# A change to a kernel

A Trainium2 kernel in Tile. Each change is traced through the code before it is run; then its result is given, and at the end why.

## The inputs

From the reference program:

~~~python
D_MODEL = 1024
BATCH = 1
SEQ = 1024
DEPTH = 1
GRID_W = 64
CTX_LEN = 256
D_POOL = 1024
POOL_GROUPS = 4
POOL_WINDOWS = (2, 4, 8, 16)
POOL_GW = D_POOL // POOL_GROUPS
D_LRU = 1024
LRU_BLOCKS = 8
LRU_BW = D_LRU // LRU_BLOCKS
LRU_CONV_W = 4
LRU_C = 8.0
D_FF = 3 * D_MODEL
FFN_CONV_W = 3
N_MOD = 6
EPS = 1e-6
D_IN = D_POOL + 2 * D_LRU + 2 * D_MODEL
SPLITS = (D_POOL, D_POOL + D_LRU, D_POOL + 2 * D_LRU, D_POOL + 2 * D_LRU + D_MODEL)
kernel_name = 'hybrid_pool_rglru_convffn_dit_block'
_drawn_inputs = setup_inputs
def setup_inputs(seed: int = 0) -> dict:
    key = jax.random.key(seed)
    ks = jax.random.split(key, 32)
    f32 = jnp.float32
    def nrm(k, shape, scale):
        return jax.random.normal(k, shape, f32) * scale
    p_lam = jax.random.uniform(ks[19], (DEPTH, 2, D_LRU), f32, 0.9, 0.999)
    return {
        'x': nrm(ks[0], (BATCH, SEQ, D_MODEL), 1.0),
        'c': nrm(ks[1], (BATCH, D_MODEL), 1.0),
        'ctx': nrm(ks[2], (BATCH, CTX_LEN, D_MODEL), 1.0),
        'c_ctx': nrm(ks[3], (D_MODEL,), 1.0),
        'w_mod': nrm(ks[4], (DEPTH, D_MODEL, N_MOD * D_MODEL), D_MODEL ** -0.5),
        'b_mod': nrm(ks[5], (DEPTH, N_MOD * D_MODEL), 0.01),
        'g_pre_mix': 1.0 + nrm(ks[6], (DEPTH, D_MODEL), 0.05),
        'g_post_mix': 1.0 + nrm(ks[7], (DEPTH, D_MODEL), 0.05),
        'g_pre_ffn': 1.0 + nrm(ks[8], (DEPTH, D_MODEL), 0.05),
        'g_post_ffn': 1.0 + nrm(ks[9], (DEPTH, D_MODEL), 0.05),
        'w_in': nrm(ks[10], (DEPTH, D_MODEL, D_IN), D_MODEL ** -0.5),
        'pool_w': nrm(ks[11], (DEPTH, POOL_GROUPS, POOL_GW, POOL_GW), POOL_GW ** -0.5),
        'pool_scale': 1.0 + nrm(ks[12], (DEPTH, D_POOL), 0.1),
        'lru_conv_w': nrm(ks[13], (DEPTH, LRU_CONV_W, D_LRU), LRU_CONV_W ** -0.5),
        'lru_conv_b': nrm(ks[14], (DEPTH, D_LRU), 0.01),
        'lru_wa': nrm(ks[15], (DEPTH, 2, LRU_BLOCKS, LRU_BW, LRU_BW), LRU_BW ** -0.5),
        'lru_ba': nrm(ks[16], (DEPTH, 2, D_LRU), 0.01),
        'lru_wx': nrm(ks[17], (DEPTH, 2, LRU_BLOCKS, LRU_BW, LRU_BW), LRU_BW ** -0.5),
        'lru_bx': nrm(ks[18], (DEPTH, 2, D_LRU), 0.01),
        'lru_lambda': jnp.log(p_lam) - jnp.log1p(-p_lam),
        'w_proj_pool': nrm(ks[20], (DEPTH, D_POOL, D_MODEL), D_POOL ** -0.5),
        'w_proj_lru': nrm(ks[21], (DEPTH, D_LRU, D_MODEL), D_LRU ** -0.5),
        'w_out': nrm(ks[22], (DEPTH, D_MODEL, D_MODEL), D_MODEL ** -0.5),
        'w_up': nrm(ks[23], (DEPTH, D_MODEL, 2 * D_FF), D_MODEL ** -0.5),
        'ffn_conv_w': nrm(ks[24], (DEPTH, FFN_CONV_W, FFN_CONV_W, 1, D_FF), 1.0 / FFN_CONV_W),
        'ffn_conv_b': nrm(ks[25], (DEPTH, D_FF), 0.01),
        'w_down': nrm(ks[26], (DEPTH, D_FF, D_MODEL), D_FF ** -0.5),
    }
def setup_inputs(seed=0):
    import zlib
    import numpy as np
    out = dict(_drawn_inputs(seed))
    spreads = {}
    factors = {'ctx': 22.851,
     'b_mod': 3.164,
     'lru_conv_b': 6.088,
     'lru_ba': 64.0,
     'lru_bx': 39.628,
     'ffn_conv_b': 8.0}
    for name, (base, spread) in spreads.items():
        noise = np.random.default_rng([zlib.crc32(name.encode()), seed]).standard_normal(out[name].shape)
        drawn = base * np.exp(spread * noise) if base else spread * noise
        out[name] = __import__('jax').numpy.asarray(drawn.astype(out[name].dtype))
    for name, factor in factors.items():
        out[name] = (out[name] * factor).astype(out[name].dtype)
    return out
~~~

## The kernel

This version passes the check below.

~~~python
from contextlib import ExitStack
import concourse.bass as bass
import concourse.tile as tile
from concourse import mybir
from concourse.masks import make_identity
from concourse._compat import with_exitstack
F32 = mybir.dt.float32
F32R = mybir.dt.float32r
AF = mybir.ActivationFunctionType
ALU = mybir.AluOpType
PSUM = bass.MemoryType.PSUM
D = 1024
SEQ = 1024
CTX = 256
P = 128
KT = 8
ROWS = 16
COLS = 64
NF = 24
NB = 8
WINDOWS = (2, 4, 8, 16)
EPS = 1e-6
SX = SEQ + CTX
_VEC_PARTS = [
    ("b_mod", 16), ("g_pre_mix", 8), ("pool_scale", 8), ("lru_conv_w", 32), ("lru_conv_b", 8),
    ("lru_ba", 16), ("lru_bx", 16), ("lam", 16), ("ffn_conv_w", 216), ("ffn_conv_b", 24), ("cc", 16),
]
VOFF = {}
_o = 0
for _n, _w in _VEC_PARTS:
    VOFF[_n] = _o
    _o += _w
NV = _o
@with_exitstack
def block_kernel(ctx: ExitStack, tc: tile.TileContext, x, cx, vecs, rowv, icnt, w_mod1, w_mod, w_in, pool_w,
                 lru_w, w_pp, w_pl, w_out, w_up, w_down, out):
    nc = tc.nc
    V, A, G, T = nc.vector, nc.scalar, nc.gpsimd, nc.tensor
    cpool = ctx.enter_context(tc.tile_pool(name="cpool", bufs=1))
    gpool = ctx.enter_context(tc.tile_pool(name="gpool", bufs=1))
    small = ctx.enter_context(tc.tile_pool(name="small", bufs=1))
    H = lambda name: gpool.tile([P, 2, KT, 2, 512], F32R, name=name, tag="H")
    vec = cpool.tile([P, NV], F32, name="vec")
    nc.sync.dma_start(vec, vecs)
    def vcol(name, i, n=1):
        return vec[:, VOFF[name] + i:VOFF[name] + i + n]
    ident = cpool.tile([P, P], F32, name="ident")
    make_identity(nc, ident)
    yl_d = tc.dram_tile([KT, P, 2, SEQ], F32, name="yl_d")
    yp_d = tc.dram_tile([KT, P, 2, SEQ], F32, name="yp_d")
    sg_d = tc.dram_tile([KT, P, 2, SEQ], F32, name="sg_d")
    gl_d = tc.dram_tile([KT, P, SEQ], F32, name="gl_d")
    m_d = tc.dram_tile([KT, P, 2, SEQ], F32, name="m_d")
    x1_d = tc.dram_tile([SEQ, D], F32, name="x1_d")
    row_d = tc.dram_tile([4, D], F32, name="row_d")
    nm = [0]
    def uid(s):
        nm[0] += 1
        return f"{s}{nm[0]}"
    def f32(ap):
        return ap.bitcast(F32)
    def split(hi, lo, src):
        A.copy(hi, src)
        V.tensor_sub(lo, src, f32(hi))
    def load_w(src, n=1024, tag="whl", bufs=3, pool=None):
        raw = gpool.tile([P, n], F32, name=uid("raw"), tag="raw", bufs=3)
        nc.sync.dma_start(raw, src)
        w = (pool or gpool).tile([P, 2, n], F32R, name=uid("whl"), tag=tag, bufs=bufs)
        split(w[:, 0, :], w[:, 1, :], raw)
        return w
    def rstd_of(ss, n):
        nb = 3 if n == 1 else 1
        ms = small.tile([P, n], F32, name=uid("ms"), tag=f"ms{n}", bufs=nb)
        V.tensor_scalar(ms, ss, 1.0 / D, EPS, op0=ALU.mult, op1=ALU.add)
        y = small.tile([P, n], F32, name=uid("rs"), tag=f"rs{n}", bufs=nb)
        A.activation(y, ms, AF.Sqrt)
        V.reciprocal(y, y)
        q = small.tile([P, n], F32, name=uid("q"), tag=f"q{n}", bufs=nb)
        V.tensor_mul(q, y, y)
        V.tensor_mul(q, q, ms)
        V.tensor_scalar(q, q, -0.5, 1.5, op0=ALU.mult, op1=ALU.add)
        V.tensor_mul(y, y, q)
        return y
    cs = cpool.tile([P, KT, 2], F32, name="cs")
    ccv = vcol("cc", 0, 16).rearrange("p (k s) -> p k s", s=2)
    S1 = cpool.tile([P, KT, 2], F32, name="S1")
    B1 = cpool.tile([P, KT, 2], F32, name="B1")
    n4 = cpool.tile([P, 16], F32, name="n4")
    p4 = cpool.tile([P, 16], F32, name="p4")
    n8 = cpool.tile([P, 16], F32, name="n8")
    hba = vcol("lru_ba", 0, 32)
    def normed_rows(src, tok_tile, dst, junk, pt_tile, n_tok):
        tiles = []
        ss = small.tile([P, n_tok], F32, name=uid("ss"), tag=f"ss{n_tok}")
        for j in range(n_tok):
            xs = tok_tile()
            nc.sync.dma_start(xs, src[j * P:(j + 1) * P, :])
            A.activation(junk(), xs.rearrange("p (a b) -> p a b", b=512), AF.Square, accum_out=ss[:, j:j + 1])
            tiles.append(xs)
        r = rstd_of(ss, n_tok)
        for j, xs in enumerate(tiles):
            V.tensor_scalar(xs, xs, r[:, j:j + 1], None, op0=ALU.mult)
            for a in range(2):
                pt = pt_tile()
                for k in range(4):
                    T.transpose(pt[:, k, :], xs[:, (4 * a + k) * P:(4 * a + k + 1) * P], ident)
                cp = A.copy if a == 0 else V.tensor_copy
                cp(dst[:, 4 * a:4 * a + 4, j * P:(j + 1) * P], pt)
    def modulate(dst_hi, dst_lo, src, k, which):
        A.activation(dst_hi, src, AF.Identity, scale=S1[:, k, which:which + 1], bias=B1[:, k, which:which + 1])
        G.tensor_scalar(src, src, S1[:, k, which:which + 1], B1[:, k, which:which + 1],
                        op0=ALU.mult, op1=ALU.add)
        V.tensor_sub(dst_lo, src, f32(dst_hi))
    hx = H("hx")
    zctx = tc.tile_pool(name="zc", bufs=1, reuse_waits="tile")
    zc = zctx.__enter__()
    hc = [zc.tile([P, KT, CTX], F32R, name=f"hc{i}", tag=f"hc{i}") for i in range(2)]
    p1ctx = tc.tile_pool(name="z1p", bufs=3, space=PSUM, reuse_waits="tile")
    pp = p1ctx.__enter__()
    pt_tile = lambda: pp.tile([P, 4, P], F32, name=uid("pt"), tag="py", bufs=2)
    with tc.tile_pool(name="z0", bufs=1, reuse_waits="tile") as zp:
        sg = small.tile([P, 16], F32, name="sgc", tag="t16")
        A.activation(sg, vcol("cc", 0, 16), AF.Sigmoid)
        V.tensor_mul(cs, ccv, sg.rearrange("p (k s) -> p k s", s=2))
        csr = zp.tile([P, 2, KT, 2], F32R, name="csr", tag="csr")
        split(csr[:, 0], csr[:, 1], cs)
        xT = [zp.tile([P, KT, 512], F32, name=f"xT{h}", tag=f"xT{h}") for h in range(2)]
        w4 = lambda: zp.tile([P, 1024], F32, name=uid("w4"), tag="w4", bufs=7)
        junk = lambda: hx[:, 1, 0:2, 0, :]
        bm = vcol("b_mod", 0, 16)
        pre = []
        def mod_block(j):
            mt = pp.tile([P, 512], F32, name=uid("mt"), tag="py", bufs=2)
            for a in range(2):
                wm = w4()
                nc.sync.dma_start(wm, w_mod1[j, a])
                wmr = zp.tile([P, 2, 1024], F32R, name=uid("wmr"), tag="wmr", bufs=3)
                split(wmr[:, 0, :], wmr[:, 1, :], wm)
                for kk in range(4):
                    for i, (ci, wi) in enumerate(((0, 0), (0, 1), (1, 0))):
                        T.matmul(mt[0:2, 0:256], csr[:, ci, 4 * a + kk, :], wmr[:, wi, kk * 256:(kk + 1) * 256],
                                 start=(a == 0 and kk == 0 and i == 0), stop=(a == 1 and kk == 3 and i == 2))
            msb = zp.tile([2, 256], F32, name=uid("msb"), tag="msb", bufs=2)
            V.tensor_copy(msb, mt[0:2, 0:256])
            for a in range(2):
                T.transpose(mt[:, 256 + 2 * a:258 + 2 * a], msb[:, a * P:(a + 1) * P], ident[0:2, 0:2])
            V.tensor_scalar(B1[:, j, :], mt[:, 256:258], bm[:, j:j + 1], None, op0=ALU.add)
            V.tensor_scalar(S1[:, j, :], mt[:, 258:260], bm[:, 8 + j:9 + j], 1.0, op0=ALU.add, op1=ALU.add)
            V.tensor_scalar(S1[:, j, :], S1[:, j, :], vcol("g_pre_mix", j), None, op0=ALU.mult)
        def mod_x(h, k):
            modulate(hx[:, h, k, 0, :], hx[:, h, k, 1, :], xT[h][:, k, :], k, 0)
        X0, XJ, WJ = 2, 7, 2
        for j in range(KT):
            if j == X0:
                normed_rows(x[0:512, :], w4, xT[0], junk, pt_tile, 4)
                for k in range(j):
                    mod_x(0, k)
            if j == XJ:
                normed_rows(x[512:1024, :], w4, xT[1], junk, pt_tile, 4)
                for k in range(j):
                    mod_x(1, k)
            mod_block(j)
            if j >= X0:
                mod_x(0, j)
            if j >= XJ:
                mod_x(1, j)
            if j == WJ:
                pre = [load_w(w_in[u]) for u in (6, 22, 30)]
    def unit_mm(ps, w, act, n_act=2, extra=None, half_outer=False):
        wv = w.rearrange("p h (k c) -> p h k c", c=P)
        if half_outer:
            for h in range(n_act):
                for k in range(KT):
                    for i, (wi, ai) in enumerate(((0, 0), (0, 1), (1, 0))):
                        T.matmul(ps[:, h * 512:(h + 1) * 512], wv[:, wi, k, :], act(h, k, ai),
                                 start=(k == 0 and i == 0), stop=(k == KT - 1 and i == 2))
            return
        for k in range(KT):
            for i, (wi, ai) in enumerate(((0, 0), (0, 1), (1, 0))):
                st, sp = (k == 0 and i == 0), (k == KT - 1 and i == 2)
                for h in range(n_act):
                    T.matmul(ps[:, h * 512:(h + 1) * 512], wv[:, wi, k, :], act(h, k, ai), start=st, stop=sp)
                if extra is not None:
                    T.matmul(extra[0], wv[:, wi, k, :], extra[1](k, ai), start=st, stop=sp)
    hx_act = lambda h, k, i: hx[:, h, k, i, :]
    ones = cpool.tile([P, P], F32, name="ones")
    G.memset(ones, 1.0)
    def mod_steps(zp, pp, rng, nbuf):
        def row(i):
            t = gpool.tile([1, D], F32, name=uid("rowb"), tag="raw", bufs=3)
            nc.sync.dma_start(t, rowv[i:i + 1, :])
            return t
        for j in rng:
            acc = zp.tile([P, D], F32, name=uid("acc"), tag="acc", bufs=1)
            for k in range(KT):
                raw = gpool.tile([P, D], F32, name=uid("rawm"), tag="raw", bufs=3)
                nc.sync.dma_start(raw, w_mod[k * P:(k + 1) * P, j * D:(j + 1) * D])
                if k == 0:
                    V.tensor_scalar(acc, raw, cs[:, k, 0:1], None, op0=ALU.mult)
                else:
                    V.scalar_tensor_tensor(acc, raw, cs[:, k, 0:1], acc, op0=ALU.mult, op1=ALU.add)
                yield
            ps = pp.tile([P, SEQ], F32, name=uid("pm"), tag="pu", bufs=nbuf)
            for h in range(2):
                T.matmul(ps[:, h * 512:(h + 1) * 512], ones, acc[:, h * 512:(h + 1) * 512],
                         start=True, stop=True)
            o = acc[0:1, :]
            V.tensor_add(o, ps[0:1, :], row(j))
            if j == 0:
                V.tensor_mul(o, o, row(4))
            elif j == 2:
                V.scalar_tensor_tensor(o, o, 1.0, row(5), op0=ALU.add, op1=ALU.mult)
            elif j == 3:
                V.tensor_mul(o, o, row(6))
            G.dma_start(row_d[j:j + 1, :], o)
            yield
    def some(gen, n):
        for _ in range(n):
            next(gen, None)
    with tc.tile_pool(name="z1", bufs=1, reuse_waits="tile") as zp:
        n_unit = [0]
        mods = mod_steps(zp, pp, (0, 1), 3)
        wload = lambda u: pre.pop(0) if pre else load_w(w_in[u])
        def gate_unit(which, c):
            w = wload(24 + 8 * which + c)
            ps = pp.tile([P, SEQ], F32, name=uid("pg"), tag="pu")
            unit_mm(ps, w, hx_act)
            s = zp.tile([P, SEQ], F32, name=uid("sg"), tag="sg", bufs=2)
            A.activation(s, ps, AF.Tanh, scale=0.5)
            G.dma_start(sg_d[c, :, which, :], s)
        for g in (3, 2, 1, 0):
            w = WINDOWS[g]
            inv = None
            ds = []
            for ci in range(2):
                c = 2 * g + ci
                wt = wload(c)
                ps = pp.tile([P, SEQ], F32, name=uid("pu"), tag="pu")
                n_unit[0] += 1
                unit_mm(ps, wt, hx_act, half_outer=n_unit[0] <= 2)
                pr = w // 2
                nr = ROWS + w - 1
                up = zp.tile([P, nr, COLS], F32, name=uid("up"), tag="up", bufs=2)
                G.memset(up[:, 0:pr, :], 0.0)
                if nr > pr + ROWS:
                    G.memset(up[:, pr + ROWS:nr, :], 0.0)
                A.copy(up[:, pr:pr + ROWS, :], ps.rearrange("p (r w) -> p r w", w=COLS))
                if inv is None:
                    inv = zp.tile([P, SEQ], F32, name=uid("inv"), tag="inv")
                    nc.sync.dma_start(inv, icnt[g:g + 1, :].to_broadcast([P, SEQ]))
                    praw = zp.tile([P, 512], F32, name=uid("praw"), tag="praw")
                    nc.sync.dma_start(praw, pool_w[g])
                    pw = zp.tile([P, 2, 512], F32R, name=uid("pw"), tag="pw", bufs=1)
                    split(pw[:, 0, :], pw[:, 1, :], praw)
                    pw = pw.rearrange("p h (o k c) -> p h o k c", o=2, k=2)
                ncl = COLS + w - 1
                q = zp.tile([P, ROWS, ncl], F32, name=uid("q"), tag="q", bufs=2)
                G.memset(q[:, :, 0:pr], 0.0)
                if ncl > pr + COLS:
                    G.memset(q[:, :, pr + COLS:ncl], 0.0)
                xa = zp.tile([P, 2048], F32, name=uid("xa"), tag="xa", bufs=2)
                cur, n, step = up, nr, 1
                while step < w:
                    n -= step
                    if 2 * step == w:
                        dst = q[:, :, pr:pr + COLS]
                    else:
                        dst = xa[:, 0:n * COLS].rearrange("p (r w) -> p r w", w=COLS)
                    V.tensor_add(dst, cur[:, 0:n, :], cur[:, step:step + n, :])
                    cur, step = dst, 2 * step
                n, step = ncl, 1
                xv = xa[:, 0:SEQ].rearrange("p (r w) -> p r w", w=COLS)
                while step < w:
                    n -= step
                    dst = xv if 2 * step == w else q[:, :, 0:n]
                    V.tensor_add(dst, q[:, :, 0:n], q[:, :, step:step + n])
                    step *= 2
                V.tensor_mul(xa[:, 0:SEQ], xa[:, 0:SEQ], inv)
                V.tensor_sub(xv, xv, up[:, pr:pr + ROWS, :])
                d = zp.tile([P, 2, SEQ], F32R, name=uid("d"), tag="d", bufs=2)
                split(d[:, 0, :], d[:, 1, :], xa[:, 0:SEQ])
                ds.append(d)
                wu = wload(16 + c)
                pu = pp.tile([P, SEQ], F32, name=uid("pu"), tag="pu")
                unit_mm(pu, wu, hx_act, half_outer=n_unit[0] <= 2)
                gl = zp.tile([P, SEQ], F32, name=uid("gl"), tag="sg", bufs=2)
                A.activation(gl, pu, AF.Gelu_apprx_tanh)
                G.dma_start(gl_d[c], gl)
                if g == 3:
                    gate_unit(0, c)
                else:
                    some(mods, 3)
            for o in range(2):
                c = 2 * g + o
                yp = zp.tile([P, 2, SEQ], F32R, name=uid("yp"), tag="yp", bufs=1)
                for h in range(2):
                    hs = slice(h * 512, (h + 1) * 512)
                    ps = pp.tile([P, 512], F32, name=uid("pw"), tag="py", bufs=2)
                    for k in range(2):
                        for i, (wi, ai) in enumerate(((0, 0), (0, 1), (1, 0))):
                            T.matmul(ps, pw[:, wi, o, k, :], ds[k][:, ai, hs],
                                     start=(k == 0 and i == 0), stop=(k == 1 and i == 2))
                    A.activation(yp[:, 0, hs], ps, AF.Copy, scale=vcol("pool_scale", c))
                    V.scalar_tensor_tensor(yp[:, 1, hs], ps, vcol("pool_scale", c), f32(yp[:, 0, hs]),
                                           op0=ALU.mult, op1=ALU.subtract)
                G.dma_start(yp_d[c], f32(yp))
            if g == 3:
                xcT = zp.tile([P, KT, CTX], F32, name="xcT", tag="xa", bufs=2)
                normed_rows(cx, lambda: zp.tile([P, D], F32, name=uid("xs"), tag="sg", bufs=2), xcT,
                            lambda: pp.tile([P, 2, 512], F32, name=uid("jk"), tag="pu"), pt_tile, 2)
                for k in range(KT):
                    modulate(hc[0][:, k, :], hc[1][:, k, :], xcT[:, k, :], k, 1)
    lam = vcol("lam", 0, 16)
    tt = lambda s: small.tile([P, 16], F32, name=uid(s), tag=s, bufs=1)
    e = tt("sp_e")
    V.tensor_scalar(e, lam, -1.0, None, op0=ALU.mult)
    V.tensor_tensor(e, e, lam, op=ALU.min)
    A.activation(e, e, AF.Exp)
    u1 = tt("sp_u")
    V.tensor_scalar(u1, e, 1.0, None, op0=ALU.add)
    l1 = tt("sp_l")
    A.activation(l1, u1, AF.Ln)
    V.tensor_scalar(u1, u1, -1.0, None, op0=ALU.add)
    eq = tt("sp_q")
    V.tensor_scalar(eq, u1, 0.0, None, op0=ALU.is_equal)
    V.tensor_add(u1, u1, eq)
    V.reciprocal(u1, u1)
    V.tensor_mul(l1, l1, u1)
    V.tensor_add(l1, l1, eq)
    V.tensor_mul(l1, l1, e)
    V.tensor_scalar(u1, lam, -1.0, 0.0, op0=ALU.mult, op1=ALU.max)
    V.tensor_add(l1, l1, u1)
    V.tensor_scalar(p4, l1, 4.0, None, op0=ALU.mult)
    V.tensor_scalar(n4, l1, -4.0, None, op0=ALU.mult)
    V.tensor_scalar(n8, l1, -8.0, None, op0=ALU.mult)
    V.tensor_scalar(hba, hba, 0.5, None, op0=ALU.mult)
    p1ctx.__exit__(None, None, None)
    with tc.tile_pool(name="z2", bufs=1, reuse_waits="tile") as zp, \
            tc.tile_pool(name="z2p", bufs=1, space=PSUM, reuse_waits="tile") as pp:
        hc_act = lambda k, i: hc[i][:, k, :]
        def gate_unit(which, c):
            w = load_w(w_in[24 + 8 * which + c])
            ps = pp.tile([P, SEQ], F32, name=uid("pg"), tag="pu", bufs=2)
            unit_mm(ps, w, hx_act)
            s = zp.tile([P, SEQ], F32, name=uid("sg"), tag="sg", bufs=2)
            A.activation(s, ps, AF.Tanh, scale=0.5)
            G.dma_start(sg_d[c, :, which, :], s)
        LC = SEQ
        def lru_in(c):
            xp = zp.tile([P, 2, SX], F32R, name=uid("xp"), tag="xp", bufs=1)
            xc = zp.tile([P, SX], F32, name=uid("xc"), tag="xc", bufs=2)
            wt = load_w(w_in[8 + c])
            wg = load_w(lru_w[c], 512, tag="wg", bufs=1, pool=zp).rearrange("p h (m c) -> p h m c", c=P)
            ps = pp.tile([P, SEQ], F32, name=uid("pu"), tag="pu", bufs=2)
            pc = pp.tile([P, CTX], F32, name=uid("pc"), tag="pcu")
            unit_mm(ps, wt, hx_act, extra=(pc, hc_act))
            cw = lambda j: vcol("lru_conv_w", j * 8 + c)
            for o, n, p in ((0, SEQ, ps), (LC, CTX, pc)):
                A.activation(xc[:, o:o + n], p, AF.Identity, scale=cw(2), bias=vcol("lru_conv_b", c))
                for j, s in ((0, 2), (1, 1)):
                    V.scalar_tensor_tensor(xc[:, o + s:o + n], p[:, 0:n - s], cw(j), xc[:, o + s:o + n],
                                           op0=ALU.mult, op1=ALU.add)
                V.scalar_tensor_tensor(xc[:, o:o + n - 1], p[:, 1:n], cw(3), xc[:, o:o + n - 1],
                                       op0=ALU.mult, op1=ALU.add)
            split(xp[:, 0, :], xp[:, 1, :], xc)
            return xp, xc, wg
        def lru_scan(c, xp, xc, wg):
            th2 = zp.tile([P, 2, SX], F32, name=uid("th"), tag="th", bufs=1)
            rs, is_ = [], []
            for d in range(2):
                for m, boff, tag in ((d, 0, "r"), (2 + d, 16, "i")):
                    alt = c == KT - 1 and m != d
                    pg = pp.tile([P, SEQ], F32, name=uid("pg"), tag="pu" if alt else "pg", bufs=2 if alt else 1)
                    pgc = pp.tile([P, CTX], F32, name=uid("pc"), tag="pcu" if alt else "pc")
                    for i, (wi, ai) in enumerate(((0, 0), (0, 1), (1, 0))):
                        for h in range(2):
                            T.matmul(pg[:, h * 512:(h + 1) * 512], wg[:, wi, m, :],
                                     xp[:, ai, h * 512:(h + 1) * 512], start=(i == 0), stop=(i == 2))
                        T.matmul(pgc, wg[:, wi, m, :], xp[:, ai, LC:SX], start=(i == 0), stop=(i == 2))
                    t = zp.tile([P, SX], F32, name=uid(tag), tag=tag, bufs=3 if tag == "i" else 2)
                    bc = hba[:, boff + d * 8 + c:boff + d * 8 + c + 1]
                    A.activation(t[:, 0:SEQ], pg, AF.Tanh, scale=0.5, bias=bc)
                    A.activation(t[:, LC:SX], pgc, AF.Tanh, scale=0.5, bias=bc)
                    (rs if tag == "r" else is_).append(t)
                r, i_ = rs[d], is_[d]
                cv = lambda t: t[:, d * 8 + c:d * 8 + c + 1]
                V.scalar_tensor_tensor(i_, i_, 1.0, xc, op0=ALU.add, op1=ALU.mult)
                th = th2[:, d, :]
                A.activation(th, r, AF.Tanh, scale=cv(p4), bias=cv(p4))
                A.activation(r, r, AF.Exp, scale=cv(n4), bias=cv(n4))
                a2 = zp.tile([P, SX], F32, name=uid("a2"), tag="a2", bufs=1)
                G.tensor_mul(a2, r, r)
                V.scalar_tensor_tensor(th, a2, 1.0, th, op0=ALU.add, op1=ALU.mult)
            A.activation(th2, th2, AF.Sqrt, scale=0.25)
            for d in range(2):
                r, i_, th = rs[d], is_[d], th2[:, d, :]
                V.tensor_mul(th, th, i_)
                if d == 0:
                    V.tensor_tensor_scan(i_[:, LC:SX], r[:, LC:SX], th[:, LC:SX], 0.0, op0=ALU.mult, op1=ALU.add)
                    V.tensor_tensor_scan(i_[:, 0:SEQ], r[:, 0:SEQ], th[:, 0:SEQ], i_[:, SX - 1:SX],
                                         op0=ALU.mult, op1=ALU.add)
                else:
                    rv = lambda t, a, b: t[:, a:b][:, ::-1]
                    V.tensor_tensor_scan(rv(i_, LC, SX), rv(r, LC, SX), rv(th, LC, SX), 0.0,
                                         op0=ALU.mult, op1=ALU.add)
                    V.tensor_tensor_scan(rv(i_, 0, SEQ), rv(r, 0, SEQ), rv(th, 0, SEQ), i_[:, LC:LC + 1],
                                         op0=ALU.mult, op1=ALU.add)
            gl = zp.tile([P, SEQ], F32, name=uid("gl"), tag="gl", bufs=1)
            nc.sync.dma_start(gl, gl_d[c])
            y = is_[0][:, 0:SEQ]
            V.tensor_add(y, y, is_[1][:, 0:SEQ])
            V.tensor_mul(y, y, gl)
            yl = zp.tile([P, 2, SEQ], F32R, name=uid("yl"), tag="ylp")
            split(yl[:, 0, :], yl[:, 1, :], y)
            G.dma_start(yl_d[c], f32(yl))
        gq = [(0, c) for c in range(6)] + [(1, c) for c in range(KT)]
        mods = mod_steps(zp, pp, (2, 3), 2)
        cur = lru_in(0)
        for c in range(KT):
            some(mods, 3)
            nxt = lru_in(c + 1) if c + 1 < KT else None
            lru_scan(c, *cur)
            cur = nxt
            if len(gq) > 6:
                gate_unit(*gq.pop(0))
    zctx.__exit__(None, None, None)
    pq = ctx.enter_context(tc.tile_pool(name="pq", bufs=1, space=PSUM, reuse_waits="tile"))
    def pbank(tag, shape=None):
        return pq.tile(shape or [P, D], F32, name=uid("p" + tag), tag=tag, bufs=2 if tag == "b" else 1)
    with tc.tile_pool(name="pj", bufs=1, reuse_waits="tile") as zp:
        yps = []
        for c in range(KT):
            t = zp.tile([P, 2, SEQ], F32R, name=uid("yps"), tag="big", bufs=8)
            G.dma_start(t, yp_d[c])
            yps.append(t)
        for j, (which, c) in enumerate(gq):
            w = load_w(w_in[24 + 8 * which + c])
            ps = pbank("bbcdbb"[j])
            unit_mm(ps, w, hx_act)
            s = zp.tile([P, SEQ], F32, name=uid("sg"), tag="mq", bufs=2)
            A.activation(s, ps, AF.Tanh, scale=0.5)
            G.dma_start(sg_d[c, :, which, :], s)
        hy = H("hy")
        for c in range(KT):
            for i in range(2):
                G.dma_start(hy[:, :, c, i, :], yl_d[c, :, i, :].rearrange("p (h t) -> p h t", h=2))
        mps = {}
        def sg_load(which, c):
            s = zp.tile([P, SEQ], F32, name=uid("sgp"), tag="sgp", bufs=5)
            nc.sync.dma_start(s, sg_d[c, :, which, :])
            return s
        def pp_unit(c):
            s = sg_load(0, c)
            w = load_w(w_pp[c])
            ps = pbank("cd"[c % 2])
            unit_mm(ps, w, lambda h, k, i: yps[k][:, i, h * 512:(h + 1) * 512])
            V.scalar_tensor_tensor(s, s, 1.0, ps, op0=ALU.add, op1=ALU.mult)
            mps[c] = s
        def pl_unit(c):
            mp = mps.pop(c)
            s = sg_load(1, c)
            w = load_w(w_pl[c])
            ps = pbank("b")
            unit_mm(ps, w, lambda h, k, i: hy[:, h, k, i, :])
            V.scalar_tensor_tensor(s, s, 1.0, ps, op0=ALU.add, op1=ALU.mult)
            V.tensor_add(s, s, mp)
            mh = zp.tile([P, SEQ], F32R, name=uid("mh"), tag="mq", bufs=2)
            ml = zp.tile([P, SEQ], F32R, name=uid("ml"), tag="mq", bufs=2)
            A.activation(mh, s, AF.Copy, scale=0.5)
            V.scalar_tensor_tensor(ml, s, 0.5, f32(mh), op0=ALU.mult, op1=ALU.subtract)
            G.dma_start(m_d[c, :, 0, :], f32(mh))
            G.dma_start(m_d[c, :, 1, :], f32(ml))
            return mh, ml
        wo = []
        for c in range(4):
            pp_unit(c)
        for c in range(KT):
            m_last = pl_unit(c)
            if c < 4:
                pp_unit(c + 4)
            if c >= 4 and c < 6:
                for k in range(4 * c - 16, 4 * c - 12):
                    wo.append(load_w(w_out[k * P:(k + 1) * P, :], tag="big", bufs=8, pool=zp))
        bcs = []
        for j in range(3):
            t = zp.tile([P, D], F32, name=f"bc{j}", tag=f"bc{j}")
            nc.sync.dma_start(t, row_d[j:j + 1, :].to_broadcast([P, D]))
            bcs.append(t)
        ga1g, B2, S2 = bcs
        h2 = H("h2")
        for t in range(8):
            mh = [zp.tile([P, KT, P], F32R, name=uid("mH"), tag="sgp", bufs=5) for i in range(2)]
            nl = KT - 1 if t < 2 else KT
            for i in range(2):
                G.dma_start(mh[i][:, 0:nl, :], m_d[0:nl, :, i, t * P:(t + 1) * P].rearrange("c p s -> p c s"))
                if t < 2:
                    V.tensor_copy(mh[i][:, nl, :], f32(m_last[i][:, t * P:(t + 1) * P]))
            ps = pbank("b")
            for k in range(KT):
                for i, (ai, wi) in enumerate(((0, 0), (0, 1), (1, 0))):
                    for h in range(2):
                        T.matmul(ps[:, h * 512:(h + 1) * 512], mh[ai][:, k, :], wo[k][:, wi, h * 512:(h + 1) * 512],
                                 start=(k == 0 and i == 0), stop=(k == KT - 1 and i == 2))
            xr = gpool.tile([P, D], F32, name=uid("xr"), tag="raw", bufs=3)
            nc.sync.dma_start(xr, x[t * P:(t + 1) * P, :])
            xo = zp.tile([P, D], F32, name=uid("xo"), tag="mq", bufs=2)
            ss = small.tile([P, 1], F32, name=uid("ss"), tag="ss1", bufs=3)
            A.activation(xo, ps, AF.Square, accum_out=ss)
            r = rstd_of(ss, 1)
            V.scalar_tensor_tensor(xo, ps, r[:, 0:1], ga1g, op0=ALU.mult, op1=ALU.mult)
            V.tensor_add(xr, xr, xo)
            G.dma_start(x1_d[t * P:(t + 1) * P, :], xr)
            ss = small.tile([P, 1], F32, name=uid("ss"), tag="ss1", bufs=3)
            A.activation(xo, xr, AF.Square, accum_out=ss)
            r = rstd_of(ss, 1)
            V.scalar_tensor_tensor(xo, xr, r[:, 0:1], S2, op0=ALU.mult, op1=ALU.mult)
            V.tensor_add(xo, xo, B2)
            pt = pbank("c", [P, KT, P])
            for k in range(KT):
                T.transpose(pt[:, k, :], xo[:, k * P:(k + 1) * P], ident)
            hs_, o = t // 4, (t % 4) * P
            A.copy(h2[:, hs_, :, 0, o:o + P], pt)
            V.tensor_sub(h2[:, hs_, :, 1, o:o + P], pt, f32(h2[:, hs_, :, 0, o:o + P]))
    with tc.tile_pool(name="ff", bufs=1, reuse_waits="tile") as zp:
        facc = [zp.tile([P, D], F32, name=f"facc{t}", tag=f"facc{t}") for t in range(8)]
        gu = {}
        def up_unit(f):
            wgt = load_w(w_up[f])
            pg = pbank("b" if f == 0 else "c")
            wu = load_w(w_up[NF + f])
            pu = pbank("d")
            act = lambda h, k, i: h2[:, h, k, i, :]
            def half(ps, w, h):
                wv = w.rearrange("p h (k c) -> p h k c", c=P)
                for k in range(KT):
                    for i, (wi, ai) in enumerate(((0, 0), (0, 1), (1, 0))):
                        T.matmul(ps[:, h * 512:(h + 1) * 512], wv[:, wi, k, :], act(h, k, ai),
                                 start=(k == 0 and i == 0), stop=(k == KT - 1 and i == 2))
            if f == 0:
                half(pg, wgt, 0)
                half(pu, wu, 0)
                half(pg, wgt, 1)
                half(pu, wu, 1)
            else:
                unit_mm(pg, wgt, act)
                unit_mm(pu, wu, act)
            gc = zp.tile([P, 2, SEQ], F32, name=uid("gc"), tag="gc", bufs=3)
            cw = lambda i, j: vcol("ffn_conv_w", (i * 3 + j) * NF + f)
            A.copy(gc[:, 0, :], pg)
            A.activation(gc[:, 1, :], pg, AF.Identity, scale=cw(1, 1), bias=vcol("ffn_conv_b", f))
            gv = gc[:, 0, :].rearrange("p (r w) -> p r w", w=COLS)
            cv = gc[:, 1, :].rearrange("p (r w) -> p r w", w=COLS)
            for i in range(3):
                for j in range(3):
                    if i == 1 and j == 1:
                        continue
                    dr, dc = i - 1, j - 1
                    r0, r1 = max(0, -dr), ROWS - max(0, dr)
                    c0, c1 = max(0, -dc), COLS - max(0, dc)
                    o = cv[:, r0:r1, c0:c1]
                    V.scalar_tensor_tensor(o, gv[:, r0 + dr:r1 + dr, c0 + dc:c1 + dc], cw(i, j), o,
                                           op0=ALU.mult, op1=ALU.add)
            A.activation(gc[:, 0, :], gc[:, 1, :], AF.Gelu_apprx_tanh)
            V.tensor_mul(gc[:, 1, :], gc[:, 0, :], pu)
            g2 = zp.tile([P, 2, SEQ], F32R, name=uid("gu"), tag="gu", bufs=4)
            split(g2[:, 0, :], g2[:, 1, :], gc[:, 1, :])
            gu[f] = g2
        def down(fs):
            ws = [load_w(w_down[f * P:(f + 1) * P, :], tag="wd", bufs=2, pool=zp) for f in fs]
            first, last = fs[0] == 0, fs[-1] == NF - 1
            ga = None
            if last:
                ga = zp.tile([P, D], F32, name="ga2g", tag="gc", bufs=3)
                nc.sync.dma_start(ga, row_d[3:4, :].to_broadcast([P, D]))
                xrs = []
                for q in range(3):
                    t2 = gpool.tile([P, 2, D], F32, name=uid("xr"), tag="whl", bufs=3)
                    nc.sync.dma_start(t2, x1_d[2 * q * P:2 * (q + 1) * P, :].rearrange("(a p) d -> p a d", p=P))
                    xrs += [t2[:, 0, :], t2[:, 1, :]]
                for t in (6, 7):
                    t1 = gpool.tile([P, D], F32, name=uid("xr"), tag="raw", bufs=3)
                    nc.sync.dma_start(t1, x1_d[t * P:(t + 1) * P, :])
                    xrs.append(t1)
            for t in range(8):
                ps = pbank("b")
                n = 3 * len(fs)
                for q, f in enumerate(fs):
                    for i, (ai, wi) in enumerate(((0, 0), (0, 1), (1, 0))):
                        for h in range(2):
                            T.matmul(ps[:, h * 512:(h + 1) * 512], gu[f][:, ai, t * P:(t + 1) * P],
                                     ws[q][:, wi, h * 512:(h + 1) * 512],
                                     start=(q == 0 and i == 0), stop=(q * 3 + i == n - 1))
                if first:
                    A.copy(facc[t], ps)
                    continue
                V.tensor_add(facc[t], facc[t], ps)
                if last:
                    xr = xrs[t]
                    ss = small.tile([P, 1], F32, name=uid("ss"), tag="ss1", bufs=3)
                    jk = zp.tile([P, D], F32, name=uid("jk"), tag="gc", bufs=3)
                    A.activation(jk, facc[t], AF.Square, accum_out=ss)
                    r = rstd_of(ss, 1)
                    V.scalar_tensor_tensor(facc[t], facc[t], r[:, 0:1], ga, op0=ALU.mult, op1=ALU.mult)
                    (V if t == 7 else G).tensor_add(xr, xr, facc[t])
                    nc.sync.dma_start(out[t * P:(t + 1) * P, :], xr)
        for f in range(NF):
            up_unit(f)
            if f % 2 == 1 and f >= 3:
                down((f - 3, f - 2))
        down((NF - 2, NF - 1))
_ORDER = ["x", "cx", "vecs", "rowv", "icnt", "w_mod1", "w_mod", "w_in", "pool_w", "lru_w", "w_pp", "w_pl",
          "w_out", "w_up", "w_down"]
def _layout(inputs):
    import numpy as np
    a = {k: np.asarray(v) for k, v in inputs.items()}
    def units(w):
        n = w.shape[1] // P
        return np.ascontiguousarray(w.reshape(KT, P, n, P).transpose(2, 1, 0, 3).reshape(n, P, KT * P))
    def cols(v):
        v = v.reshape(-1, P)
        return v.T
    parts = {
        "b_mod": cols(a["b_mod"][0][:2 * D]),
        "g_pre_mix": cols(a["g_pre_mix"][0]),
        "pool_scale": cols(a["pool_scale"][0]),
        "lru_conv_w": cols(a["lru_conv_w"][0]),
        "lru_conv_b": cols(a["lru_conv_b"][0]),
        "lru_ba": cols(a["lru_ba"][0]),
        "lru_bx": cols(a["lru_bx"][0]),
        "lam": cols(a["lru_lambda"][0]),
        "ffn_conv_w": cols(a["ffn_conv_w"][0]),
        "ffn_conv_b": cols(a["ffn_conv_b"][0]),
        "cc": np.stack([a["c"][0].reshape(KT, P), a["c_ctx"].reshape(KT, P)], axis=2).transpose(1, 0, 2).reshape(P, 16),
    }
    vecs = np.ascontiguousarray(np.concatenate([parts[n] for n, _ in _VEC_PARTS], axis=1))
    rowv = np.ascontiguousarray(np.stack(
        [a["b_mod"][0][(2 + j) * D:(3 + j) * D] for j in range(4)]
        + [a["g_post_mix"][0], a["g_pre_ffn"][0], a["g_post_ffn"][0]]))
    icnt = np.zeros((4, SEQ), np.float32)
    for g, w in enumerate(WINDOWS):
        def cnt(n):
            p = np.arange(n)
            return np.clip(p + w - w // 2, 0, n) - np.clip(p - w // 2, 0, n)
        icnt[g] = (1.0 / (cnt(ROWS)[:, None] * cnt(COLS)[None, :])).reshape(-1).astype(np.float32)
    wm1 = np.ascontiguousarray(
        a["w_mod"][0][:, :2 * D].reshape(2, 4, P, 2, KT, P).transpose(4, 0, 2, 1, 3, 5).reshape(KT, 2, P, 1024))
    pw = a["pool_w"][0].reshape(4, 2, P, 2, P).transpose(0, 2, 3, 1, 4).reshape(4, P, 512)
    wa, wx = a["lru_wa"][0], a["lru_wx"][0]
    lw = np.stack([wa[0], wa[1], wx[0], wx[1]], axis=2).reshape(NB, P, 512)
    return {
        "x": np.ascontiguousarray(a["x"][0]), "cx": np.ascontiguousarray(a["ctx"][0]),
        "vecs": vecs, "rowv": rowv, "icnt": icnt,
        "w_mod1": wm1, "w_mod": np.ascontiguousarray(a["w_mod"][0][:, 2 * D:]), "w_in": units(a["w_in"][0]),
        "pool_w": np.ascontiguousarray(pw), "lru_w": np.ascontiguousarray(lw),
        "w_pp": units(a["w_proj_pool"][0]), "w_pl": units(a["w_proj_lru"][0]),
        "w_out": np.ascontiguousarray(a["w_out"][0]), "w_up": units(a["w_up"][0]),
        "w_down": np.ascontiguousarray(a["w_down"][0]),
    }
def kernel(**inputs):
    import numpy as np
    import concourse.bacc as _bacc
    from concourse.bass_utils import run_bass_kernel_spmd as _run
    nc = _bacc.Bacc("TRN2", target_bir_lowering=False, num_devices=1)
    data = _layout(inputs)
    arrays, args = {}, []
    for name in _ORDER:
        arr = data[name]
        arrays[f"in_{name}_dram"] = arr
        args.append(nc.dram_tensor(f"in_{name}_dram", arr.shape, mybir.dt.from_np(arr.dtype), kind="ExternalInput").ap())
    args.append(nc.dram_tensor("out_0_dram", (SEQ, D), F32, kind="ExternalOutput").ap())
    with tile.TileContext(nc) as tc:
        block_kernel(tc, *args)
    r = _run(nc, [arrays], core_ids=[0])
    return np.asarray(r.results[0]["out_0_dram"]).reshape(1, SEQ, D)
~~~

## The check

Each version is built for the chip and then run in the instruction-level simulator with its race detector on. The run must end, and the outputs must be finite and agree with the reference within bounds. A version can fail by a data race, a semaphore race, a deadlock, NaN or inf, wrong values, a read of memory that it has not written, or a refusal by the build. The simulator fills memory that was never written with NaN and refuses most reads of bytes that still belong to an earlier tile. Tile gives a tile its slot at its first write; tiles of one tag take their slots in the order in which the code first writes them, while other ready work may be reordered; a deadlock over slots is found when the kernel is built.

## Change 1, to the kernel above

~~~diff
--- before.py
+++ after.py
@@ -428,6 +428,7 @@
     def pbank(tag, shape=None):
         return pq.tile(shape or [P, D], F32, name=uid("p" + tag), tag=tag, bufs=2 if tag == "b" else 1)
     with tc.tile_pool(name="pj", bufs=1, reuse_waits="tile") as zp:
+        NSG, NMQ = 5, 2
         yps = []
         for c in range(KT):
             t = zp.tile([P, 2, SEQ], F32R, name=uid("yps"), tag="big", bufs=8)
@@ -437,7 +438,7 @@
             w = load_w(w_in[24 + 8 * which + c])
             ps = pbank("bbcdbb"[j])
             unit_mm(ps, w, hx_act)
-            s = zp.tile([P, SEQ], F32, name=uid("sg"), tag="mq", bufs=2)
+            s = zp.tile([P, SEQ], F32, name=uid("sg"), tag="mq", bufs=NMQ)
             A.activation(s, ps, AF.Tanh, scale=0.5)
             G.dma_start(sg_d[c, :, which, :], s)
         hy = H("hy")
@@ -446,7 +447,7 @@
                 G.dma_start(hy[:, :, c, i, :], yl_d[c, :, i, :].rearrange("p (h t) -> p h t", h=2))
         mps = {}
         def sg_load(which, c):
-            s = zp.tile([P, SEQ], F32, name=uid("sgp"), tag="sgp", bufs=5)
+            s = zp.tile([P, SEQ], F32, name=uid("sgp"), tag="sgp", bufs=NSG)
             nc.sync.dma_start(s, sg_d[c, :, which, :])
             return s
         def pp_unit(c):
@@ -464,8 +465,8 @@
             unit_mm(ps, w, lambda h, k, i: hy[:, h, k, i, :])
             V.scalar_tensor_tensor(s, s, 1.0, ps, op0=ALU.add, op1=ALU.mult)
             V.tensor_add(s, s, mp)
-            mh = zp.tile([P, SEQ], F32R, name=uid("mh"), tag="mq", bufs=2)
-            ml = zp.tile([P, SEQ], F32R, name=uid("ml"), tag="mq", bufs=2)
+            mh = zp.tile([P, SEQ], F32R, name=uid("mh"), tag="mq", bufs=NMQ)
+            ml = zp.tile([P, SEQ], F32R, name=uid("ml"), tag="mq", bufs=NMQ)
             A.activation(mh, s, AF.Copy, scale=0.5)
             V.scalar_tensor_tensor(ml, s, 0.5, f32(mh), op0=ALU.mult, op1=ALU.subtract)
             G.dma_start(m_d[c, :, 0, :], f32(mh))
@@ -488,8 +489,17 @@
             bcs.append(t)
         ga1g, B2, S2 = bcs
         h2 = H("h2")
+        xos = []
+        def h2_tile(t, after):
+            pt = pbank("c", [P, KT, P])
+            with tc.issue_after(after.ins):
+                for k in range(KT):
+                    T.transpose(pt[:, k, :], xos[t][:, k * P:(k + 1) * P], ident)
+            hs_, o = t // 4, (t % 4) * P
+            A.copy(h2[:, hs_, :, 0, o:o + P], pt)
+            V.tensor_sub(h2[:, hs_, :, 1, o:o + P], pt, f32(h2[:, hs_, :, 0, o:o + P]))
         for t in range(8):
-            mh = [zp.tile([P, KT, P], F32R, name=uid("mH"), tag="sgp", bufs=5) for i in range(2)]
+            mh = [zp.tile([P, KT, P], F32R, name=uid("mH"), tag="sgp", bufs=NSG) for i in range(2)]
             nl = KT - 1 if t < 2 else KT
             for i in range(2):
                 G.dma_start(mh[i][:, 0:nl, :], m_d[0:nl, :, i, t * P:(t + 1) * P].rearrange("c p s -> p c s"))
@@ -499,11 +509,11 @@
             for k in range(KT):
                 for i, (ai, wi) in enumerate(((0, 0), (0, 1), (1, 0))):
                     for h in range(2):
-                        T.matmul(ps[:, h * 512:(h + 1) * 512], mh[ai][:, k, :], wo[k][:, wi, h * 512:(h + 1) * 512],
+                        mm = T.matmul(ps[:, h * 512:(h + 1) * 512], mh[ai][:, k, :], wo[k][:, wi, h * 512:(h + 1) * 512],
                                  start=(k == 0 and i == 0), stop=(k == KT - 1 and i == 2))
             xr = gpool.tile([P, D], F32, name=uid("xr"), tag="raw", bufs=3)
             nc.sync.dma_start(xr, x[t * P:(t + 1) * P, :])
-            xo = zp.tile([P, D], F32, name=uid("xo"), tag="mq", bufs=2)
+            xo = zp.tile([P, D], F32, name=uid("xo"), tag="mq", bufs=NMQ)
             ss = small.tile([P, 1], F32, name=uid("ss"), tag="ss1", bufs=3)
             A.activation(xo, ps, AF.Square, accum_out=ss)
             r = rstd_of(ss, 1)
@@ -513,37 +523,39 @@
             ss = small.tile([P, 1], F32, name=uid("ss"), tag="ss1", bufs=3)
             A.activation(xo, xr, AF.Square, accum_out=ss)
             r = rstd_of(ss, 1)
-            V.scalar_tensor_tensor(xo, xr, r[:, 0:1], S2, op0=ALU.mult, op1=ALU.mult)
-            V.tensor_add(xo, xo, B2)
-            pt = pbank("c", [P, KT, P])
+            V.scalar_tensor_tensor(xr, xr, r[:, 0:1], S2, op0=ALU.mult, op1=ALU.mult)
+            V.tensor_add(xr, xr, B2)
+            xos.append(xr)
+            if t >= 2:
+                h2_tile(t - 2, mm)
+        h2_tile(6, mm)
+        h2_act = lambda h, k, i: h2[:, h, k, i, :]
+        def half(ps, w, h):
+            wv = w.rearrange("p h (k c) -> p h k c", c=P)
             for k in range(KT):
-                T.transpose(pt[:, k, :], xo[:, k * P:(k + 1) * P], ident)
-            hs_, o = t // 4, (t % 4) * P
-            A.copy(h2[:, hs_, :, 0, o:o + P], pt)
-            V.tensor_sub(h2[:, hs_, :, 1, o:o + P], pt, f32(h2[:, hs_, :, 0, o:o + P]))
+                for i, (wi, ai) in enumerate(((0, 0), (0, 1), (1, 0))):
+                    mm = T.matmul(ps[:, h * 512:(h + 1) * 512], wv[:, wi, k, :], h2_act(h, k, ai),
+                                  start=(k == 0 and i == 0), stop=(k == KT - 1 and i == 2))
+            return mm
+        w0 = [load_w(w_up[0]), load_w(w_up[NF])]
+        ps0 = [pbank("b"), pbank("d")]
+        half(ps0[0], w0[0], 0)
+        h2_tile(7, half(ps0[1], w0[1], 0))
     with tc.tile_pool(name="ff", bufs=1, reuse_waits="tile") as zp:
         facc = [zp.tile([P, D], F32, name=f"facc{t}", tag=f"facc{t}") for t in range(8)]
         gu = {}
         def up_unit(f):
-            wgt = load_w(w_up[f])
-            pg = pbank("b" if f == 0 else "c")
-            wu = load_w(w_up[NF + f])
-            pu = pbank("d")
-            act = lambda h, k, i: h2[:, h, k, i, :]
-            def half(ps, w, h):
-                wv = w.rearrange("p h (k c) -> p h k c", c=P)
-                for k in range(KT):
-                    for i, (wi, ai) in enumerate(((0, 0), (0, 1), (1, 0))):
-                        T.matmul(ps[:, h * 512:(h + 1) * 512], wv[:, wi, k, :], act(h, k, ai),
-                                 start=(k == 0 and i == 0), stop=(k == KT - 1 and i == 2))
             if f == 0:
-                half(pg, wgt, 0)
-                half(pu, wu, 0)
-                half(pg, wgt, 1)
-                half(pu, wu, 1)
+                pg, pu = ps0
+                half(pg, w0[0], 1)
+                half(pu, w0[1], 1)
             else:
-                unit_mm(pg, wgt, act)
-                unit_mm(pu, wu, act)
+                wgt = load_w(w_up[f])
+                pg = pbank("c")
+                wu = load_w(w_up[NF + f])
+                pu = pbank("d")
+                unit_mm(pg, wgt, h2_act)
+                unit_mm(pu, wu, h2_act)
             gc = zp.tile([P, 2, SEQ], F32, name=uid("gc"), tag="gc", bufs=3)
             cw = lambda i, j: vcol("ffn_conv_w", (i * 3 + j) * NF + f)
             A.copy(gc[:, 0, :], pg)
~~~

### Trace

1. The hunks in order.
 - `NSG, NMQ = 5, 2` names the old counts for tags `sgp` and `mq`; no count changes.
 - `h2_tile(t, after)` holds the eight transposes into `pbank("c", ...)`, the copy into `h2[..., 0, ...]` and the subtraction into `h2[..., 1, ...]`. The transposes sit under `tc.issue_after(after.ins)`.
 - The loop's matmul result is kept as `mm`.
 - The scaled and shifted row block is written back into `xr` (tag `raw`, 3 slots) instead of `xo` (tag `mq`), and `xr` goes into `xos`.
 - Transposes run two trips late: `h2_tile(t - 2, mm)`, then `h2_tile(6, mm)`.
 - `w0` (tags `raw`, `whl`) and `ps0` (tags `b`, `d`) move into the `pj` block. The first halves of up unit 0 run there, and `h2_tile(7, ...)` follows.
 - `up_unit(0)` runs only the second halves.

2. Names and indices. At t=2 the call is `h2_tile(0, mm)`, with `xos` holding entries 0, 1, 2. At t=7 it is `h2_tile(5, mm)`. After the loop come 6 and 7. In `h2_tile(7, half(...))` the argument is evaluated first, so `half` is traced before the transposes, and it ends in `return mm`. All of 0..7 are covered once. For t=7, `hs_, o` is 1, 384, so columns 384:512 of half 1 are written. `ps0`, `w0` and `h2_act` are bound in the function body before `up_unit` runs.

3. In-place `xr`. The order in code is: `V.tensor_add(xr, xr, xo)`, `G.dma_start(x1_d[...], xr)`, Square reading `xr`, then `V.scalar_tensor_tensor(xr, xr, r[:, 0:1], S2, ...)`. Could `x1_d` receive the scaled value? The DMA reads `xr` and the later Vector write hits the same tile, a write after read that Tile tracks and turns into a wait on the DMA's completion. The Square on ScalarE is ordered the same way. Source and destination patterns are identical, with no partial overlap, so the element order is harmless. `x1_d` keeps the residual, which the last `down` reads. The operands are all F32 in SBUF, and `ident` is F32, as the transpose had with `xo`.

4. Slots of `raw`. The first writes are xr0, xr1, xr2, xr3... on three slots. xr3 needs xr0 released, whose last reader is the transposes of tile 0, traced in trip 2 after the last matmul of trip 2. That matmul needs mh of trip 2, `wo`, and a `b` slot. `b` has two slots, so ps2 needs ps0's readers, which need xo0, and none of it needs xr3. Middle trip: xr5 needs `h2_tile(2)`, which follows mm4. Trip 7: xr7 needs `h2_tile(4)`, which follows mm6. No arrow points from an mm back to the xr that waits for it.

5. The end of the ring. The raw of `w_up[0]` takes xr5's slot, freed by `h2_tile(5)` behind mm7. The raw of `w_up[NF]` takes xr6's slot, freed by `h2_tile(6)`, also behind mm7. Could `h2_tile(7)` be waiting on a weight that waits for xr7? The transposes of 7 follow `half(ps0[1], w0[1], 0)`, which needs only those two raws. The next `raw` tile after them is that of `load_w(w_up[1])` in `up_unit(1)`, traced later. So the held xr7 blocks nothing that its release needs. Two weights fit in the two slots beside xr7.

6. `mq` and `m_last`. xo0 takes the slot of the last `mh`, read by `V.tensor_copy` in trips 0 and 1. The trip 1 copy needs only a `sgp` slot: 2 + 2 = 4 of 5 are used. xo0 therefore waits for copies that depend on no xo and no transpose. The delayed transposes begin at trip 2 and add nothing to this chain. xo is now released after its use as Square output, sooner than before.

7. PSUM. `b` is 2 slots x 2 banks, `c` 2 banks, `d` 2 banks: 8 of 8, unchanged. Each half of a `ps0` tile is 512 fp32, one whole bank. The Trainium skill's PSUM page says a first matmul clears bits only in its own bank, so starting half 1 later leaves half 0's finished sums alone. `ps0[0]` follows ps7 in tag `b` and takes ps6's slot. `d` was last used by a `pp_unit`. `c` is passed from tile 6 to tile 7 after its copy and subtraction, then to unit 1's `pg`. Both `ps0` tiles live in `pq`, which stays open across the `pj` exit.

8. Is `h2` read before it is written? The early halves read `h2[:, 0, k, i, :]`, tiles 0..3, traced in trips 2..5. The second halves in `up_unit(0)` read half 1, tiles 4..7, with `h2_tile(7)` traced before them. Were the dependence taken over the whole tile, the copy of 7 would only wait for `half`, behind which its transposes already stand. The first write of `h2` waits for `hy`, whose last readers are in `pl_unit(7)`, all earlier.

9. `whl`: three slots, `w0` holds two, `w_up[1]` the third, and `w_up[NF + 1]` waits for `w0[0]`, whose last reader is `half(pg, w0[0], 1)` in `up_unit(0)`, traced earlier. That reader waits for `h2_tile(7)`, which step 5 showed is free. No cycle here.

10. The `issue_after` edge. It is a NoSync edge to an already traced TensorE instruction, applied to transposes on that same engine. It carries no data: data order comes from `xr`, `pt` and `h2` tracking. Every edge points back in trace order, and the chains of steps 4 to 6 show no loop of it with the slot releases above. The attribute `.ins` on the returned matmul is not defined in the printed lines.

11. Engines. On ScalarE the copy of tile t-2 stands after the Squares of trip t and needs mm(t), which precedes them anyway. On the GpSimd queue the `x1_d` store of trip t needs xr(t), hence mm(t-1), hence the mh of trip t-1, already issued. Space: no tag grows.

12. Weighing. No fault was found. The riskiest new access is the long hold of `xr` in `raw` until its late transposes. It is closed by `h2_tile(t - 2, mm)` preceding xr(t+1), and by `h2_tile(7, ...)` preceding `load_w(w_up[1])`. The arithmetic is unchanged. The forecast is that the version passes, with a small remainder for a slot deadlock or a builder objection to the new edge.

Verdict before the run: it passes the check (chance of passing: 88 in 100).

### Result

The version passed the check.

## Why change 1 passed

A near version deadlocked:

~~~text
DeadlockException: Deadlock detected!
Tile sgp556_4721 (needed by I-4722, InstDMACopy from kernel.py::451) is waiting for a slot of tag 'sgp' of pool 'pj' (bufs=4); all of that tag's slots are held by sgp540_4493, sgp544_4550, sgp548_4607, sgp552_4664.
Tile pb579_4970 (needed by I-4971, InstMatmult from kernel.py::182) is waiting for a slot of tag 'b' of pool 'pq' (bufs=2); all of that tag's slots are held by pb559_4728, pb569_4849.
Tile pc585_5034 (needed by I-5035, InstMatmult from kernel.py::182) is waiting for a slot of tag 'c' of pool 'pq' (bufs=1); all of that tag's slots are held by pc565_4792.
[cut]
~~~

From that version to this one:

~~~diff
--- before.py
+++ after.py
@@ -429,5 +429,5 @@
         return pq.tile(shape or [P, D], F32, name=uid("p" + tag), tag=tag, bufs=2 if tag == "b" else 1)
     with tc.tile_pool(name="pj", bufs=1, reuse_waits="tile") as zp:
-        NSG, NMQ = 4, 3
+        NSG, NMQ = 5, 2
         yps = []
         for c in range(KT):
@@ -524,7 +524,7 @@
             A.activation(xo, xr, AF.Square, accum_out=ss)
             r = rstd_of(ss, 1)
-            V.scalar_tensor_tensor(xo, xr, r[:, 0:1], S2, op0=ALU.mult, op1=ALU.mult)
-            V.tensor_add(xo, xo, B2)
-            xos.append(xo)
+            V.scalar_tensor_tensor(xr, xr, r[:, 0:1], S2, op0=ALU.mult, op1=ALU.mult)
+            V.tensor_add(xr, xr, B2)
+            xos.append(xr)
             if t >= 2:
                 h2_tile(t - 2, mm)
~~~

The place most easily broken is the supply of `sgp` slots. Before the first `pl_unit`, `for c in range(4): pp_unit(c)` leaves four gate tiles live in `mps`. `pl_unit(0)` then calls `s = sg_load(1, c)`, a fifth tile, and only the later `V.tensor_add(s, s, mp)` gives the first of the four back. Four held plus one is five, exactly `NSG` in `NSG, NMQ = 5, 2`.

The near version had `NSG, NMQ = 4, 3`. Its message names `sgp556` waiting with bufs=4 while `sgp540`, `sgp544`, `sgp548` and `sgp552` hold every slot. A `pp_unit` draws four names (`sgp`, `raw`, `whl`, `pc` or `pd`), so those are units 0 to 3 and `sgp556` belongs to `pl_unit(0)`. The release of `sgp540` needs the tile that waits for it. The waits of `pb579` and `pc585` are likely consequences.

The rule is from the code and the message: a slot may not be needed by the instruction chain that would free it.

The second hunk keeps the late transposes' source in `xr` instead of `xo`, so `mq` is not held until the transposes; that this let `mq` return to two slots is likely, not run.

On a chip. No chip run of this version is shown, and a pass in the simulator leaves that open.

The trace in hindsight. Step 1 decided the point on which the near version failed: "no count changes" keeps `sgp` at 5. The trace never ran that tag through `pp_unit` and `pl_unit`, though; step 6 counts it only for the `mH` tiles, 4 of 5, and the tight moment is earlier, 5 of 5. Steps 4, 5 and 9 close the holds that this change adds, and their slot counts hold on recount. Step 10 left `.ins` on the returned matmul open, as its definition is not printed; the result settles that it builds, and that the new edges and the longer hold of `xr` form no cycle.

To carry over. When a change moves slots between tags, count for each tag the tiles still live when the next one is first written, and check that the release of one of them does not depend on that new tile.
